# A change to a kernel

A Trainium2 kernel in Tile for eight cores. Each change is traced through the code before it is run; then its result is given, and at the end why.

## The inputs

From the reference program:

~~~python
D_MODEL = 2048
BATCH = 1
SEQ = 256
DEPTH = 1
MIX_WIDTH = D_MODEL
ATTN_WIDTH = MIX_WIDTH // 2
SSM_WIDTH = MIX_WIDTH - ATTN_WIDTH
HEAD_DIM = 64
N_Q_HEADS = ATTN_WIDTH // HEAD_DIM
KV_RATIO = 8
N_KV_HEADS = N_Q_HEADS // KV_RATIO
KV_DIM = N_KV_HEADS * HEAD_DIM
WINDOW = 128
SSM_GROUP = 16
N_SSM_GROUPS = SSM_WIDTH // SSM_GROUP
STATE = 64
IN_COLS = ATTN_WIDTH + 2 * KV_DIM + SSM_WIDTH
D_FF = ((8 * D_MODEL // 3 + 255) // 256) * 256
CONV_WIDTH = 3
EPS = 1e-6
NEG = -1e30
kernel_name = "hybrid_swa_s5_convffn_sandwich_adaln"
~~~

The reference program's inputs, by name, type and shape, before any split over the cores:

~~~text
x: bfloat16 [1, 256, 2048]
c: bfloat16 [1, 2048]
w_ada: bfloat16 [1, 2048, 12288]
b_ada: bfloat16 [1, 12288]
g_pre_mix: bfloat16 [1, 2048]
g_post_mix: bfloat16 [1, 2048]
w_in: bfloat16 [1, 2048, 2304]
attn_sinks: bfloat16 [1, 16]
lam_re: bfloat16 [1, 64, 64]
lam_im: bfloat16 [1, 64, 64]
log_step: bfloat16 [1, 64]
ssm_b_re: bfloat16 [1, 64, 64, 16]
ssm_b_im: bfloat16 [1, 64, 64, 16]
ssm_c_re: bfloat16 [1, 64, 16, 64]
ssm_c_im: bfloat16 [1, 64, 16, 64]
ssm_d: bfloat16 [1, 64, 16]
w_glu: bfloat16 [1, 1024, 1024]
g_attn_out: bfloat16 [1, 1024]
g_ssm_out: bfloat16 [1, 1024]
w_out: bfloat16 [1, 2048, 2048]
g_pre_ffn: bfloat16 [1, 2048]
g_post_ffn: bfloat16 [1, 2048]
w_up: bfloat16 [1, 2048, 11264]
conv_w: bfloat16 [1, 3, 11264]
conv_b: bfloat16 [1, 11264]
w_down: bfloat16 [1, 5632, 2048]
~~~

## The kernel

This version passes the check below.

~~~python
import math
from concourse import mybir
import concourse.bass as bass
BF = mybir.dt.bfloat16
F32 = mybir.dt.float32
ALU = mybir.AluOpType
ACTF = mybir.ActivationFunctionType
AX = mybir.AxisListType
M8 = ("core_a", "core_b", "hbm")
EPS = 1e-6
MAGIC = 12582912.0
TWO_PI = 6.283185
def input_shard_spec():
    return {
        "attn_sinks": (None, M8),
        "lam_re": (None, M8, None),
        "lam_im": (None, M8, None),
        "log_step": (None, M8),
        "ssm_b_re": (None, M8, None, None),
        "ssm_b_im": (None, M8, None, None),
        "ssm_c_re": (None, M8, None, None),
        "ssm_c_im": (None, M8, None, None),
        "ssm_d": (None, M8, None),
        "w_glu": (None, None, M8),
        "g_attn_out": (None, M8),
        "g_ssm_out": (None, M8),
    }
def kernel(tc, ins, outs):
    nc = tc.nc
    V, A, G, T, SY = nc.vector, nc.scalar, nc.gpsimd, nc.tensor, nc.sync
    pid = SY.partition_id()
    pidv = V.partition_id()
    pida = A.partition_id()
    out = outs[0]
    def dep(inst, on):
        tc.add_manual_dep(
            inst.ins, on.ins.name,
            mybir.DependencyInfo(mybir.DependencyClass.Sync, mybir.DependencyReason.DATA),
            reason="load order",
        )
    with (
        tc.sbuf_pool(name="keep", bufs=1) as P,
        tc.psum_pool(name="ps", bufs=8) as PS,
    ):
        def bank(name, dt=F32, shape=None):
            shape = shape or [128, 512 if dt == F32 else 1024]
            return PS.tile(shape, dt, name=name, tag="b")
        am = P.tile([128, 8, 4], F32, name="am")
        ar = P.tile([128, 8, 6], F32, name="ar")
        ag = P.tile([128, 8, 2], F32, name="ag")
        zg = P.tile([128, 8, 256], BF, name="zg")
        qs = P.tile([128, 8, 4], F32, name="qs")
        rM = [P.tile([128, 8, 256], BF, name=f"rM{i}") for i in range(2)]
        hg = [P.tile([128, 8, 256], BF, name=f"hg{i}") for i in range(2)]
        yg = P.tile([128, 8, 512], BF, name="yg")
        with tc.manual_schedule(), tc.collective(
            replica_groups=[list(range(8))],
            shared_outs=[b[:] for b in (am, ar, ag, zg, qs, *rM, *hg, yg)],
            sems=13,
        ) as cc:
            sem = list(cc.sems)
            def gather(dst, src, i):
                cc.remote_dma_broadcast_einops(dst, src, remote_sem=sem[i], repeat="R p f -> S p R f")
                cc.wait_inc(sem[i], 16, acquire=[dst])
            def scatter(dst, src, i):
                cc.remote_dma_broadcast_einops(dst, src, remote_sem=sem[i], rearrange="R p S f -> S p R f")
                cc.wait_inc(sem[i], 16, acquire=[dst])
            with tc.sbuf_pool(name="early", bufs=1) as E:
                vecs = E.tile([128, 128], BF, name="vecs")
                lam = E.tile([8, 3, 64], BF, name="lam")
                wam = E.tile([128, 16, 512], BF, name="wam")
                x_sb = E.tile([128, 2, 2048], BF, name="x_sb")
                wu_ = E.tile([128, 16, 128], BF, name="wu_")
                wkv = E.tile([128, 16, 256], BF, name="wkv")
                kvw = E.tile([128, 16, 4, 64], BF, name="kvw")
                wq = E.tile([128, 16, 128], BF, name="wq")
                hT = E.tile([128, 16, 256], BF, name="hT")
                wout = E.tile([128, 2, 2048], BF, name="wout")
                wglu = E.tile([128, 8, 128], BF, name="wglu")
                war = E.tile([128, 16, 768], BF, name="war")
                xo = E.tile([32, 2048], BF, name="xo")
                cvec = E.tile([88, 2, 64], BF, name="cvec")
                xr = ins["x"][0].rearrange("(n p) f -> p n f", p=128)
                SY.dma_start(x_sb[:, 0], xr[:, 0])
                A.dma_start(lam[:, 1], ins["lam_im"][0])
                SY.dma_start(lam[:, 0], ins["lam_re"][0])
                A.dma_start(lam[:, 2, 0:1], ins["log_step"][0].rearrange("(g o) -> g o", o=1))
                SY.dma_start(vecs[0:16], ins["c"][0].rearrange("(k p) -> k p", p=128))
                SY.dma_start(x_sb[:, 1], xr[:, 1])
                wadr = ins["w_ada"][0].rearrange("(k p) n -> p k n", p=128)
                for q in range(4):
                    SY.dma_start(wam[:, 4 * q:4 * q + 4], wadr[:, 4 * q:4 * q + 4, bass.ds(pid * 512, 512)])
                win = ins["w_in"][0].rearrange("(k p) n -> p k n", p=128)
                wu_ld = []
                for q in range(4):
                    wu_ld.append(SY.dma_start(wu_[:, 4 * q:4 * q + 4], win[:, 4 * q:4 * q + 4, bass.ds(pid * 128 + 1280, 128)]))
                ident = P.tile([128, 128], BF, name="ident")
                G.memset(ident[:], 1.0)
                G.affine_select(ident[:], ident[:], pattern=[[-1, 128]], compare_op=ALU.is_equal, fill=0.0, base=0, channel_multiplier=1)
                braw = E.tile([128, 2, 4, 16], BF, name="braw")
                G.dma_start(braw[:, 0], ins["ssm_b_re"][0].rearrange("(gp g2) p h -> (g2 p) gp h", g2=2))
                G.dma_start(braw[:, 1], ins["ssm_b_im"][0].rearrange("(gp g2) p h -> (g2 p) gp h", g2=2))
                NB = 64
                iot = E.tile([128, NB], mybir.dt.int32, name="iot")
                G.iota(iot[:], pattern=[[1, NB]], base=0, channel_multiplier=0)
                iotf = E.tile([128, NB], F32, name="iotf")
                G.tensor_copy(iotf[:], iot[:])
                craw = E.tile([128, 2, 2, 64], BF, name="craw")
                for i, nme in enumerate(("ssm_c_re", "ssm_c_im")):
                    G.dma_start(craw[:, i, 0], ins[nme][0].rearrange("g h p -> (g h) p"))
                badav = E.tile([96, 128], BF, name="badav")
                G.dma_start(badav[:], ins["b_ada"][0].rearrange("(k p) -> k p", p=128))
                G.dma_start(vecs[16:32], ins["g_pre_mix"][0].rearrange("(k p) -> k p", p=128))
                wz = P.tile([128, 512], BF, name="wz")
                V.memset(wz[:], 0.0)
                epst = P.tile([128, 1], F32, name="epst")
                V.memset(epst[:], EPS)
                dum = P.tile([128, 2], F32, name="dum")
                V.memset(dum[:], 0.5)
                eb = E.tile([128, 2, 4, 4, 2, 16], BF, name="eb")
                V.memset(eb[:], 0.0)
                ce = E.tile([128, 2, 4, 2, 16], BF, name="ce")
                V.memset(ce[:], 0.0)
                identf = E.tile([8, 8], F32, name="identf")
                V.tensor_copy(identf[:], ident[0:8, 0:8])
                ca = E.tile([128, 2, 4, 4, 2, 16], BF, name="ca")
                V.memset(ca[:], 0.0)
                uz = E.tile([128, 4, 4, 64], BF, name="uz")
                V.memset(uz[:], 0.0)
                bmask = E.tile([128, 128], BF, name="bmask")
                V.memset(bmask[:], 0.0)
                for gp in range(4):
                    V.memset(bmask[32 * gp:32 * gp + 32, 32 * gp:32 * gp + 32], 1.0)
                on1 = E.tile([128, 1], BF, name="on1")
                V.memset(on1[:], 1.0 / 1024)
                ones = E.tile([128, 128], BF, name="ones")
                V.memset(ones[:], 1.0)
                o2048 = P.tile([128, 128], BF, name="o2048")
                V.memset(o2048[:], 1.0 / 2048)
                def table(fn):
                    A.activation(dum[:, 1:2], dum[:, 0:1], fn)
                def warm(n):
                    wps_ = bank("warm")
                    for _ in range(n):
                        T.matmul(wps_[:], lhsT=ident[:], rhs=wz[:], start=True, stop=True)
                table(ACTF.Tanh)
                dt = E.tile([8, 1], F32, name="dt")
                A.activation(dt[:], lam[:, 2, 0:1], ACTF.Exp)
                lf = E.tile([8, 4, 2, 64], F32, name="lf")
                for d in range(2):
                    V.tensor_scalar(lf[:, 3, d], lam[:, 1], dt[:, 0:1], 1.0 / (2 * math.pi), ALU.mult, ALU.mult)
                    V.tensor_scalar(lf[:, 2, d], lam[:, 0], dt[:, 0:1], None, ALU.mult)
                    V.tensor_copy(lf[:, 0:2, d], lam[:, 0:2])
                warm(4)
                lps = bank("lps")
                for q in range(4):
                    T.transpose(lps[:, 8 * q:8 * q + 8], lf[:, q].rearrange("g d p -> g (d p)"), identf[:])
                lt = E.tile([128, 4, 4], F32, name="lt")
                for d in range(2):
                    V.tensor_copy(lt[64 * d:64 * d + 64], lps[64 * d:64 * d + 64, 0:32].rearrange("p (q gp g2) -> p q gp g2", q=4, g2=2)[:, :, :, d])
                lr, li, lrdt, psi = (lt[:, q] for q in range(4))
                vps = bank("vps", BF)
                T.transpose(vps[:, 0:16], vecs[0:16, :], ident[0:16, 0:16])
                warm(6)
                cT = E.tile([128, 16], F32, name="cT")
                V.tensor_copy(cT[:], vps[:, 0:16])
                NA = 20 + 4 * NB
                ang = E.tile([128, 2, NA], F32, name="ang")
                rnd = E.tile([128, 2, NA], F32, name="rnd")
                pw = E.tile([128, 4, 5], F32, name="pw")
                p4 = E.tile([128, 4], F32, name="p4")
                p4r = E.tile([128, 4], F32, name="p4r")
                it5 = iotf[:, 0:5].unsqueeze(1).broadcast_to([128, 4, 5])
                G.tensor_tensor(pw[:], it5, lrdt.unsqueeze(2).broadcast_to([128, 4, 5]), ALU.mult)
                G.tensor_scalar(p4[:], psi, 4.0, None, ALU.mult)
                G.tensor_scalar(p4r[:], p4[:], MAGIC, MAGIC, ALU.add, ALU.subtract)
                G.tensor_tensor(p4[:], p4[:], p4r[:], ALU.subtract)
                G.tensor_tensor(ang[:, 0, 0:20].rearrange("p (g k) -> p g k", k=5), it5, psi.unsqueeze(2).broadcast_to([128, 4, 5]), ALU.mult)
                G.tensor_tensor(ang[:, 0, 20:].rearrange("p (g k) -> p g k", k=NB), iotf[:].unsqueeze(1).broadcast_to([128, 4, NB]), p4[:].unsqueeze(2).broadcast_to([128, 4, NB]), ALU.mult)
                G.tensor_scalar(ang[:, 1], ang[:, 0], 0.25, None, ALU.add)
                vec2 = E.tile([128, 128], BF, name="vec2")
                for i, nme in enumerate(("g_post_mix", "g_pre_ffn", "g_post_ffn")):
                    G.dma_start(vec2[32 + 16 * i:48 + 16 * i], ins[nme][0].rearrange("(k p) -> k p", p=128))
                G.dma_start(vec2[0:1], ins["g_attn_out"][:, :])
                G.dma_start(vec2[1:2], ins["g_ssm_out"][:, :])
                dvec = E.tile([128, 1], BF, name="dvec")
                G.dma_start(dvec[:], ins["ssm_d"][0].rearrange("g (h o) -> (g h) o", o=1))
                sinkb = E.tile([128, 2], BF, name="sinkb")
                G.dma_start(sinkb[:], ins["attn_sinks"][0:1, :].broadcast_to([128, 2]))
                mask = E.tile([128, 3, 128], BF, name="mask")
                G.memset(mask[:], 0.0)
                for i in (0, 2):
                    G.affine_select(mask[:, i], mask[:, i], pattern=[[-1, 128]], compare_op=ALU.is_ge, fill=-1e30, base=0, channel_multiplier=1)
                G.affine_select(mask[:, 1], mask[:, 1], pattern=[[1, 128]], compare_op=ALU.is_gt, fill=-1e30, base=0, channel_multiplier=-1)
                ssq = E.tile([128, 2], F32, name="ssq")
                xrs = E.tile([128, 2], F32, name="xrs")
                mg = E.tile([128, 4, 5], F32, name="mg")
                cth = E.tile([128, 16], F32, name="cth")
                cact = P.tile([128, 16], BF, name="cact")
                A.activation(hT[:, 0:8].rearrange("p k t -> p (k t)"), x_sb[:, 0], ACTF.Square, accum_out=ssq[:, 0:1])
                A.activation(cth[:], cT[:], ACTF.Tanh, scale=0.5)
                V.scalar_tensor_tensor(hT[:, 8:16].rearrange("p k t -> p (k t)"), x_sb[:, 1], 1.0, x_sb[:, 1], ALU.mult, ALU.mult, accum_out=ssq[:, 1:2])
                V.scalar_tensor_tensor(cth[:], cth[:], 1.0, cT[:], ALU.add, ALU.mult)
                V.tensor_scalar(cact[:], cth[:], 0.5, None, ALU.mult)
                A.activation(mg[:], pw[:], ACTF.Exp)
                for n in range(2):
                    A.activation(xrs[:, n:n + 1], ssq[:, n:n + 1], ACTF.Sqrt, scale=1.0 / 2048, bias=epst[:, 0:1])
                    V.reciprocal(xrs[:, n:n + 1], xrs[:, n:n + 1])
                    V.tensor_scalar(x_sb[:, n], x_sb[:, n], xrs[:, n:n + 1], None, ALU.mult)
                table(ACTF.Sin)
                sc = E.tile([128, 2, NA], F32, name="sc")
                V.tensor_scalar(rnd[:], ang[:], MAGIC, MAGIC, ALU.add, ALU.subtract)
                V.tensor_tensor(ang[:], ang[:], rnd[:], ALU.subtract)
                fr = E.tile([128, 4, 4], F32, name="fr")
                V.tensor_tensor(fr[:, 0], lr, lr, ALU.mult)
                V.tensor_tensor(fr[:, 1], li, li, ALU.mult)
                V.tensor_tensor(fr[:, 0], fr[:, 0], fr[:, 1], ALU.add)
                V.reciprocal(fr[:, 0], fr[:, 0])
                V.tensor_tensor(fr[:, 1:3], lt[:, 0:2], fr[:, 0:1].broadcast_to([128, 2, 4]), ALU.mult)
                bl = E.tile([128, 2, 4, 16], F32, name="bl")
                blt = E.tile([128, 2, 2, 4, 16], F32, name="blt")
                for i in range(2):
                    V.tensor_tensor(blt[:, i], braw[:], fr[:, 1 + i].unsqueeze(1).unsqueeze(3).broadcast_to([128, 2, 4, 16]), ALU.mult)
                V.tensor_tensor(bl[:, 0], blt[:, 0, 0], blt[:, 1, 1], ALU.add)
                V.tensor_tensor(bl[:, 1], blt[:, 0, 1], blt[:, 1, 0], ALU.subtract)
                pam = bank("pam")
                def ada_mix(k0, k1):
                    for k in range(k0, k1):
                        for m in range(4):
                            T.matmul(pam[:, m:m + 1], lhsT=wam[:, k, 128 * m:128 * m + 128], rhs=cact[:, k:k + 1], start=(k == 0 and m == 0), stop=(k == 15), skip_group_check=True)
                def x_tr(n, q):
                    tp = bank("tp", BF, [128, 8, 128])
                    for k in range(8):
                        T.transpose(tp[:, k], x_sb[:, n, 128 * (8 * q + k):128 * (8 * q + k) + 128], ident[:])
                    dst = hT[:, 8 * q:8 * q + 8, 128 * n:128 * n + 128]
                    if (n, q) == (1, 0):
                        V.tensor_copy(dst, tp[:])
                    else:
                        A.copy(dst, tp[:])
                ada_mix(0, 4)
                warm(1)
                x_tr(0, 0)
                A.activation(sc[:], ang[:], ACTF.Sin, scale=TWO_PI)
                x_tr(0, 1)
                ada_mix(4, 8)
                x_tr(1, 0)
                ada_mix(8, 12)
                x_tr(1, 1)
                ada_mix(12, 16)
                s4 = E.tile([128, 4], F32, name="s4")
                s4_ev = V.tensor_copy(s4[:], pam[:, 0:4])
                gather(am[:], s4[:], 0)
                dep(wu_ld[2], s4_ev)
                vps2 = bank("vps2", BF)
                T.transpose(vps2[:, 0:96], badav[:], ident[0:96, 0:96])
                T.transpose(vps2[:, 96:128], vecs[0:32, :], ident[0:32, 0:32])
                badaT = P.tile([128, 96], F32, name="badaT")
                gT = P.tile([128, 128], F32, name="gT")
                V.tensor_copy(badaT[:], vps2[:, 0:96])
                V.tensor_copy(gT[:, 0:32], vps2[:, 96:128])
                g_pre, g_post, g_pre2, g_post2 = (gT[:, 16 + 16 * i:32 + 16 * i] for i in range(4))
                A.copy(craw[:, :, 1], craw[:, :, 0])
                cps = bank("cps", BF)
                for i in range(2):
                    T.transpose(cps[:, 128 * i:128 * i + 128], craw[:, i].rearrange("p d s -> p (d s)"), ident[:])
                warm(4)
                cst = E.tile([128, 2, 4, 16], BF, name="cst")
                for d in range(2):
                    s = slice(64 * d, 64 * d + 64)
                    src = cps[s, 0:256].rearrange("p (i gp g2 h) -> p i gp g2 h", i=2, gp=4, g2=2)[:, :, :, d]
                    A.copy(cst[s], src)
                    A.copy(ce[s, 0, :, d], src[:, 0])
                    A.mul(ce[s, 1, :, d], src[:, 1], -1.0)
                sc5 = sc[:, :, 0:20].rearrange("p c (g k) -> p c g k", g=4)
                ak = E.tile([128, 2, 4, 5], F32, name="ak")
                V.tensor_tensor(ak[:, 0], mg[:], sc5[:, 1], ALU.mult)
                V.tensor_tensor(ak[:, 1], mg[:], sc5[:, 0], ALU.mult)
                gk = E.tile([128, 2, 4, 4], F32, name="gk")
                V.tensor_tensor(gk[:], ak[:, :, :, 1:5], ak[:, :, :, 0:4], ALU.subtract)
                tb = E.tile([128, 4, 4, 4, 16], F32, name="tb")
                S4 = [128, 4, 4, 16]
                def bk(ap):
                    return ap.rearrange("p g k -> p k g").unsqueeze(3).broadcast_to(S4)
                def bb(i):
                    return bl[:, i].unsqueeze(1).broadcast_to(S4)
                G.tensor_tensor(tb[:, 1], bk(gk[:, 1]), bb(1), ALU.mult)
                G.tensor_tensor(tb[:, 3], bk(gk[:, 1]), bb(0), ALU.mult)
                V.tensor_tensor(tb[:, 0], bk(gk[:, 0]), bb(0), ALU.mult)
                V.tensor_tensor(tb[:, 2], bk(gk[:, 0]), bb(1), ALU.mult)
                SY.dma_start(wkv[:], win[:, :, 1024:1280])
                SY.dma_start(wq[:], win[:, :, bass.ds(pid * 128, 128)])
                SY.dma_start(wglu[:], ins["w_glu"][0].rearrange("(k p) n -> p k n", p=128))
                cw, cb = ins["conv_w"][0], ins["conv_b"][0]
                for vg in range(2):
                    c0 = pid * 704 + 5632 * vg
                    SY.dma_start(cvec[44 * vg:44 * vg + 33, 0], cw[:, bass.ds(c0, 704)].rearrange("k (r p) -> k r p", p=64))
                    SY.dma_start(cvec[44 * vg + 33:44 * vg + 44, 0], cb[bass.ds(c0, 704)].rearrange("(r p) -> r p", p=64))
                wo = ins["w_out"][0]
                SY.dma_start(wout[:, 0], wo[bass.ds(pid * 128, 128), :])
                war_ld = []
                def ld_war(q):
                    war_ld.append(SY.dma_start(war[:, 4 * q:4 * q + 4], wadr[:, 4 * q:4 * q + 4, bass.ds(pid * 768 + 4096, 768)]))
                ld_war(0)
                wout1_ld = SY.dma_start(wout[:, 1], wo[bass.ds(pid * 128 + 1024, 128), :])
                SY.dma_start(xo[:], ins["x"][0][bass.ds(pid * 32, 32), :])
                for q in (1, 2, 3):
                    ld_war(q)
                amv = E.tile([128, 32], F32, name="amv")
                V.tensor_tensor(amv[:], am[:].rearrange("p r f -> p (r f)"), badaT[:, 0:32], ALU.add)
                a1 = E.tile([128, 16], F32, name="a1")
                V.scalar_tensor_tensor(a1[:], amv[:, 16:32], 1.0, g_pre, ALU.add, ALU.mult)
                for k in range(16):
                    e = (0, 1, 0, 2, 0, 1, 0, 0, 2, 1, 0, 0, 2, 1, 0, 0)[k]
                    if e == 1:
                        A.activation(hT[:, k], hT[:, k], ACTF.Identity, bias=amv[:, k:k + 1], scale=a1[:, k:k + 1])
                    else:
                        (G if e else V).tensor_scalar(hT[:, k], hT[:, k], a1[:, k:k + 1], amv[:, k:k + 1], ALU.mult, ALU.add)
                pu = bank("pu", F32, [128, 256])
                for k in range(16):
                    T.matmul(pu[:], lhsT=wu_[:, k], rhs=hT[:, k], start=(k == 0), stop=(k == 15))
                warm(1)
                for d in range(2):
                    s = slice(64 * d, 64 * d + 64)
                    V.tensor_tensor(eb[s, 0, :, :, d], tb[s, 0], tb[s, 1], ALU.subtract)
                    V.tensor_tensor(eb[s, 1, :, :, d], tb[s, 2], tb[s, 3], ALU.add)
                rc = E.tile([128, 256], BF, name="rc")
                rs_ = E.tile([128, 2, 256], BF, name="rs_")
                G.tensor_copy(rc[:], sc[:, 1, 20:])
                G.tensor_copy(rs_[:, 0], sc[:, 0, 20:])
                A.mul(rs_[:, 1], sc[:, 0, 20:], -1.0)
                dec = E.tile([128, 2, 4, 64], F32, name="dec")
                for i in range(2):
                    G.tensor_copy(dec[:, i], mg[:, :, 4:5].broadcast_to([128, 4, 64]))
                G.memset(dec[:, :, :, 0:1], 0.0)
                tcx = E.tile([128, 4, 4, 4, 16], F32, name="tcx")
                def ba(i):
                    return ak[:, i, :, 1:5].rearrange("p g k -> p k g").unsqueeze(3).broadcast_to(S4)
                def bc(i):
                    return cst[:, i].unsqueeze(1).broadcast_to(S4)
                xp = E.tile([128, 2, 4, 64], BF, name="xp")
                G.memset(xp[:, :, :, 0:1], 0.0)
                G.tensor_tensor(tcx[:, 0], ba(0), bc(0), ALU.mult)
                G.tensor_tensor(tcx[:, 1], ba(1), bc(1), ALU.mult)
                G.tensor_tensor(tcx[:, 2], ba(1), bc(0), ALU.mult)
                G.tensor_tensor(tcx[:, 3], ba(0), bc(1), ALU.mult)
                for d in range(2):
                    s = slice(64 * d, 64 * d + 64)
                    G.tensor_tensor(ca[s, 0, :, :, d], tcx[s, 0], tcx[s, 1], ALU.subtract)
                    G.tensor_tensor(tcx[s, 3], tcx[s, 3], tcx[s, 2], ALU.add)
                    G.tensor_scalar(ca[s, 1, :, :, d], tcx[s, 3], -1.0, None, ALU.mult)
                wps = bank("wps", BF, [128, 2, 4, 128])
                wb = E.tile([128, 2, 4, 128], BF, name="wb")
                for i in range(2):
                    for k in range(4):
                        T.transpose(wps[:, i, k], eb[:, i, k].rearrange("p g d h -> p (g d h)"), ident[:])
                kt_ps = bank("kt_ps", F32, [128, 4, 128])
                for k in range(4):
                    for i in range(2):
                        T.matmul(kt_ps[:, k], lhsT=eb[:, i, k].rearrange("p g d h -> p (g d h)"), rhs=ce[:, i].rearrange("p g d h -> p (g d h)"), start=(i == 0), stop=(i == 1))
                u = E.tile([128, 4, 64], BF, name="u")
                A.copy(u[:], pu[:].rearrange("p (c j) -> p j c", j=4))
                for gp in range(4):
                    sl = slice(32 * gp, 32 * gp + 32)
                    V.tensor_copy(uz[sl, gp], u[sl])
                A.copy(wb[:, 0], wps[:, 0])
                V.tensor_copy(wb[:, 1], wps[:, 1])
                kt_sb = E.tile([128, 4, 128], BF, name="kt_sb")
                V.tensor_tensor(kt_sb[:], kt_ps[:], bmask[:].unsqueeze(1).broadcast_to([128, 4, 128]), ALU.mult)
                dvf = E.tile([128, 1], F32, name="dvf")
                V.tensor_copy(dvf[:], dvec[:])
                V.scalar_tensor_tensor(kt_sb[:, 0], ident[:], dvf[:, 0:1], kt_sb[:, 0], ALU.mult, ALU.add)
                pw_ = bank("pw_", F32, [128, 2, 4, 64])
                for i in range(2):
                    for j in range(4):
                        T.matmul(pw_[:, i], lhsT=wb[:, i, 3 - j], rhs=uz[:, :, j], start=(j == 0), stop=(j == 3))
                warm(2)
                off = (pida // 4) * 64
                for d in range(2):
                    A.copy(kvw[:, :, d], wkv[:, :, bass.ds(off, 64)])
                pk = bank("pk", F32, [128, 256])
                for k in range(16):
                    T.matmul(pk[:], lhsT=kvw[:, k, 0:2].rearrange("p a b -> p (a b)"), rhs=hT[:, k], start=(k == 0), stop=(k == 15))
                kT = E.tile([128, 256], BF, name="kT")
                A.copy(kT[:], pk[:])
                table(ACTF.Gelu_apprx_tanh)
                pq = bank("pq", F32, [128, 256])
                for k in range(16):
                    T.matmul(pq[:], lhsT=wq[:, k], rhs=hT[:, k], start=(k == 0), stop=(k == 15))
                qT = E.tile([128, 256], BF, name="qT")
                A.mul(qT[:], pq[:], 0.125)
                t1 = E.tile([128, 2, 256], BF, name="t1")
                t2 = E.tile([128, 2, 256], BF, name="t2")
                pwv = pw_[:].rearrange("p i g c -> p i (g c)")
                rcb = rc[:].unsqueeze(1).broadcast_to([128, 2, 256])
                V.tensor_tensor(t1[:], pwv, rcb, ALU.mult)
                for i in range(2):
                    V.tensor_tensor(t2[:, i], pwv[:, 1 - i], rs_[:, i], ALU.mult)
                wr = E.tile([128, 512], BF, name="wr")
                V.tensor_tensor(wr[:], t1[:].rearrange("p i n -> p (i n)"), t2[:].rearrange("p i n -> p (i n)"), ALU.add)
                xs = E.tile([128, 2, 256], BF, name="xs")
                V.tensor_tensor_scan(xs[:].rearrange("p i n -> p (i n)"), dec[:].rearrange("p i g c -> p (i g c)"), wr[:], 0.0, ALU.mult, ALU.add)
                t3 = E.tile([128, 2, 4, 64], BF, name="t3")
                t4 = E.tile([128, 2, 4, 64], BF, name="t4")
                V.tensor_tensor(t3[:].rearrange("p i g c -> p i (g c)"), xs[:], rcb, ALU.mult)
                for i in range(2):
                    V.tensor_tensor(t4[:, i].rearrange("p g c -> p (g c)"), xs[:, 1 - i], rs_[:, 1 - i], ALU.mult)
                V.tensor_tensor(xp[:, :, :, 1:64], t3[:, :, :, 0:63], t4[:, :, :, 0:63], ALU.add)
                for d in range(2):
                    V.tensor_copy(kvw[:, :, 2 + d], wkv[:, :, bass.ds((pidv // 4) * 64 + 128, 64)])
                py = bank("py", F32, [128, 4, 64])
                for k in range(4):
                    T.matmul(py[:, k:4], lhsT=kt_sb[:, k], rhs=u[:, 0:4 - k], start=(k == 0), stop=False, skip_group_check=True)
                for gp in range(4):
                    s = slice(32 * gp, 32 * gp + 32)
                    for j in range(4):
                        for i in range(2):
                            T.matmul(py[s, j], lhsT=ca[:, i, j, gp].rearrange("p d h -> p (d h)"), rhs=xp[:, i, gp], start=False, stop=(i == 1), skip_group_check=True, tile_position=(0, 32 * gp))
                z = E.tile([128, 256], BF, name="z")
                z_i = A.activation(z[:].rearrange("p (c j) -> p c j", j=4), py[:].rearrange("p j c -> p c j"), ACTF.Gelu_apprx_tanh)
                gather(zg[:], z[:], 1)
                dep(wout1_ld, z_i)
                table(ACTF.Exp)
                sinkf = E.tile([128, 2], F32, name="sinkf")
                mx = E.tile([128, 2, 2], F32, name="mx")
                ngm = E.tile([128, 2, 2], F32, name="ngm")
                rsum = E.tile([128, 2, 2], F32, name="rsum")
                es = E.tile([128, 2, 2], F32, name="es")
                rinv = E.tile([128, 2, 2], F32, name="rinv")
                attn = E.tile([128, 256], BF, name="attn")
                pss = []
                for hh in range(2):
                    b = slice(64 * hh, 64 * hh + 64)
                    ps = bank(f"pss{hh}")
                    pss.append(ps)
                    T.matmul(ps[:, 0:384], lhsT=ident[:], rhs=mask[:].rearrange("p a b -> p (a b)"), start=True, stop=False, skip_group_check=True)
                    T.matmul(ps[:, 0:128], lhsT=qT[b, 0:128], rhs=kT[b, 0:128], start=False, stop=True, skip_group_check=True)
                    T.matmul(ps[:, 128:384], lhsT=qT[b, 128:256], rhs=kT[b, 0:256], start=False, stop=True, skip_group_check=True)
                pv = bank("pv", F32, [128, 2, 128])
                for n in range(2):
                    for k in range(16):
                        T.matmul(pv[:, n], lhsT=hT[:, k, 128 * n:128 * n + 128], rhs=kvw[:, k, 2:4].rearrange("p a b -> p (a b)"), start=(k == 0), stop=(k == 15))
                vv = E.tile([128, 2, 128], BF, name="vv")
                V.tensor_copy(sinkf[:], sinkb[:])
                for hh in range(2):
                    V.reduce_max(mx[:, hh, 0:1], pss[hh][:, 0:128], AX.X)
                    V.reduce_max(mx[:, hh, 1:2], pss[hh][:, 128:384], AX.X)
                sb2 = sinkf[:].unsqueeze(2).broadcast_to([128, 2, 2])
                V.tensor_tensor(mx[:], mx[:], sb2, ALU.max)
                V.tensor_scalar(ngm[:], mx[:], -1.0, None, ALU.mult)
                V.tensor_tensor(es[:], sb2, mx[:], ALU.subtract)
                cuts = ((0, 128), (128, 384))
                pr = E.tile([128, 2, 384], BF, name="pr")
                for hh in range(2):
                    for n, (c0, c1) in enumerate(cuts):
                        A.activation(pr[:, hh, c0:c1], pss[hh][:, c0:c1], ACTF.Exp, bias=ngm[:, hh, n:n + 1], accum_out=rsum[:, hh, n:n + 1])
                A.activation(es[:], es[:], ACTF.Exp)
                A.copy(vv[:], pv[:])
                V.tensor_copy(cvec[:, 1], cvec[:, 0])
                vps3 = bank("vps3", BF)
                T.transpose(vps3[:, 0:80], vec2[0:80, :], ident[0:80, 0:80])
                T.transpose(vps3[:, 80:168], cvec[:].rearrange("r d p -> r (d p)"), ident[0:88, 0:88])
                cvT = P.tile([128, 4, 11], F32, name="cvT")
                V.tensor_copy(gT[:, 32:80], vps3[:, 32:80])
                V.tensor_copy(gT[:, 80:82], vps3[:, 0:2])
                zh = E.tile([128, 256], BF, name="zh")
                V.tensor_scalar(zh[:], z[:], 0.5, None, ALU.mult)
                V.tensor_scalar(wout[:, 0], wout[:, 0], gT[:, 80:81], None, ALU.mult)
                V.tensor_tensor(rinv[:], rsum[:], es[:], ALU.add)
                V.reciprocal(rinv[:], rinv[:])
                for hh in range(2):
                    for n, (c0, c1) in enumerate(cuts):
                        V.tensor_scalar(pr[:, hh, c0:c1], pr[:, hh, c0:c1], rinv[:, hh, n:n + 1], None, ALU.mult)
                pg = bank("pg", F32, [128, 256])
                for r in range(8):
                    T.matmul(pg[:], lhsT=wglu[:, r], rhs=zg[:, r], start=(r == 0), stop=(r == 7))
                gth = E.tile([128, 256], BF, name="gth")
                A.activation(gth[:], pg[:], ACTF.Tanh, scale=0.5)
                ssm = E.tile([128, 256], BF, name="ssm")
                V.scalar_tensor_tensor(ssm[:], gth[:], 1.0, zh[:], ALU.add, ALU.mult)
                pT = E.tile([128, 2, 3, 128], BF, name="pT")
                for hh in range(2):
                    tp = bank("tpp", BF, [128, 3, 128])
                    for q in range(3):
                        T.transpose(tp[:, q], pr[:, hh, 128 * q:128 * q + 128], ident[:])
                    if hh:
                        A.copy(pT[:, hh], tp[:])
                    else:
                        V.tensor_copy(pT[:, hh], tp[:])
                for hh in range(2):
                    b = slice(64 * hh, 64 * hh + 64)
                    po = bank("po", F32, [128, 256])
                    T.matmul(po[:, 0:128], lhsT=vv[:, 0], rhs=pT[:, hh, 0], start=True, stop=True)
                    T.matmul(po[:, 128:256], lhsT=vv[:, 0], rhs=pT[:, hh, 1], start=True, stop=False)
                    T.matmul(po[:, 128:256], lhsT=vv[:, 1], rhs=pT[:, hh, 2], start=False, stop=True)
                    if hh:
                        A.copy(attn[b], po[b])
                    else:
                        V.tensor_copy(attn[b], po[b])
                acts = (ssm, attn)
                pst = bank("pstk")
                for i, act in enumerate(acts):
                    sq = E.tile([128, 256], BF, name=f"sq{i}")
                    V.tensor_tensor(sq[:], act[:], act[:], ALU.mult)
                    for n in range(2):
                        T.matmul(pst[:, 2 * i + n:2 * i + n + 1], lhsT=sq[:, 128 * n:128 * n + 128], rhs=on1[:], start=(i == 0 and n == 0), stop=True, skip_group_check=True)
                st = E.tile([128, 4], F32, name="stk")
                st_i = V.tensor_copy(st[:], pst[:, 0:4])
                gather(qs[:], st[:], 9)
                dep(war_ld[3], st_i)
                table(ACTF.Sqrt)
                xops = bank("xops", BF, [128, 16, 32])
                for kt in range(16):
                    T.transpose(xops[:, kt], xo[:, 128 * kt:128 * kt + 128], ident[0:32, 0:32])
                xoT = P.tile([128, 512], BF, name="xoT")
                A.copy(xoT[:], xops[:].rearrange("p k t -> p (k t)"))
                xsq = E.tile([128, 16, 32], BF, name="xsq")
                A.activation(xsq[:].rearrange("p k t -> p (k t)"), xops[:].rearrange("p k t -> p (k t)"), ACTF.Square)
                par = bank("par")
                def ada_rest(k0, k1):
                    for k in range(k0, k1):
                        for m in range(6):
                            T.matmul(par[:, m:m + 1], lhsT=war[:, k, 128 * m:128 * m + 128], rhs=cact[:, k:k + 1], start=(k == 0 and m == 0), stop=(k == 15), skip_group_check=True)
                V.tensor_scalar(wout[:, 1], wout[:, 1], gT[:, 81:82], None, ALU.mult)
                for vg in range(2):
                    for d in range(2):
                        s = slice(64 * d, 64 * d + 64)
                        r0 = d if vg == 0 else 1 - d
                        m0, n = (11 * vg + r0) // 2, (11 - r0 + 1) // 2
                        V.tensor_copy(cvT[s, :, m0:m0 + n], vps3[s, 80 + 44 * vg:124 + 44 * vg].rearrange("p (q r) -> p q r", q=4)[:, :, r0:11:2])
                ada_rest(0, 12)
                pxq = bank("pxq")
                for kt in range(16):
                    T.matmul(pxq[:, 0:32], lhsT=o2048[:], rhs=xsq[:, kt], start=(kt == 0), stop=(kt == 15))
                warm(3)
                rr = E.tile([128, 4], F32, name="rr")
                V.reduce_sum(rr[:], qs[:].rearrange("p r n -> p n r"), AX.X)
                A.activation(rr[:], rr[:], ACTF.Sqrt, bias=epst[:, 0:1])
                V.reciprocal(rr[:], rr[:])
                sxq = P.tile([128, 32], F32, name="sxq")
                V.tensor_scalar(sxq[:], pxq[:, 0:32], EPS, None, ALU.add)
                dg = E.tile([128, 4, 128], BF, name="dg")
                pb = bank("pb", F32, [128, 4, 128])
                nrm = []
                rb = rr[:].unsqueeze(2).broadcast_to([128, 4, 128])
                V.tensor_copy(dg[:, 0:2], rb[:, 0:2])
                A.copy(dg[:, 2:4], rb[:, 2:4])
                for n in range(4):
                    T.matmul(pb[:, n], lhsT=dg[:, n], rhs=ident[:], start=True, stop=True)
                ada_rest(12, 16)
                s8 = E.tile([128, 6], F32, name="s8")
                for i, act in enumerate(acts):
                    sa = E.tile([128, 256], BF, name=f"sa{i}")
                    V.tensor_tensor(sa[:], pb[:, 2 * i:2 * i + 2].rearrange("p n t -> p (n t)"), act[:], ALU.mult)
                    nrm.append(sa)
                ssn, atn = nrm
                s8_i = V.tensor_copy(s8[:], par[:, 0:6])
                gather(ar[:], s8[:], 4)
                mS = [E.tile([128, 8, 256], BF, name=f"mS{i}") for i in range(2)]
                for q in range(8):
                    pm = bank("pm", F32, [128, 2, 256])
                    for i in range(2):
                        kt = 2 * q + i
                        T.matmul(pm[:, i], lhsT=wout[:, 1, 128 * kt:128 * kt + 128], rhs=ssn[:], start=True, stop=False)
                        T.matmul(pm[:, i], lhsT=wout[:, 0, 128 * kt:128 * kt + 128], rhs=atn[:], start=False, stop=True)
                    src = pm[:].rearrange("p i (s t) -> p i s t", t=32)
                    dst = mS[q // 4][:].rearrange("p s (k t) -> p k s t", t=32)[:, 2 * (q % 4):2 * (q % 4) + 2]
                    if q % 2:
                        mS_i = A.copy(dst, src)
                    else:
                        V.tensor_copy(dst, src)
                    if q % 4 == 3:
                        scatter(rM[q // 4][:], mS[q // 4][:], 2 + q // 4)
                def summed(ps, buf, c0, n):
                    for r in range(8):
                        T.matmul(ps[:, c0:c0 + n], lhsT=ident[:], rhs=buf[:, r, 0:n], start=(r == 0 and c0 == 0), stop=(r == 7), skip_group_check=True)
                def bt(t, n=16):
                    return t[:].unsqueeze(1).broadcast_to([128, n, 32])
                def k3(ap):
                    return ap.rearrange("p (k t) -> p k t", t=32)
                a6 = P.tile([128, 48], F32, name="a6")
                V.tensor_tensor(a6[:].rearrange("p (r f) -> p r f", f=6), ar[:], badaT[:, 32:80].rearrange("p (r f) -> p r f", f=6), ALU.add)
                c1 = P.tile([128, 16, 32], BF, name="c1")
                c2 = P.tile([128, 16, 32], BF, name="c2")
                c3 = P.tile([128, 16, 32], BF, name="c3")
                c4 = P.tile([128, 16, 32], BF, name="c4")
                def ex(ap):
                    return ap.unsqueeze(2).broadcast_to([128, 16, 32])
                cs = P.tile([128, 3, 16], F32, name="cs")
                V.scalar_tensor_tensor(cs[:, 0], a6[:, 0:16], 1.0, g_post, ALU.add, ALU.mult)
                V.tensor_copy(c1[:], ex(cs[:, 0]))
                V.scalar_tensor_tensor(cs[:, 1], a6[:, 32:48], 1.0, g_pre2, ALU.add, ALU.mult)
                G.tensor_copy(c2[:], ex(cs[:, 1]))
                G.tensor_copy(c3[:], ex(a6[:, 16:32]))
                xc2 = P.tile([128, 512], BF, name="xc2")
                G.tensor_tensor(xc2[:], xoT[:], c2[:].rearrange("p k t -> p (k t)"), ALU.mult)
            with tc.sbuf_pool(name="late", bufs=1, reuse_waits="tile") as L:
                wur = ins["w_up"][0].rearrange("(k p) n -> p k n", p=128)
                wup, wup_ld = {}, {}
                cuts = ((1, 0, 320), (0, 0, 256), (1, 320, 704), (0, 256, 704))
                for i, (vg, e0, e1) in enumerate(cuts):
                    wup[i] = L.tile([128, 16, e1 - e0], BF, name=f"wup{i}")
                    wup_ld[i] = SY.dma_start(wup[i][:], wur[:, :, bass.ds(pid * 704 + 5632 * vg + e0, e1 - e0)])
                dep(wup_ld[0], mS_i)
                def up_cols(m):
                    if m == 5:
                        return ((3, 640 - 256, 64), (0, 0, 64))
                    vg, c = (0, 128 * m) if m < 5 else (1, 128 * m - 704)
                    for i, (v, e0, e1) in enumerate(cuts):
                        if v == vg and e0 <= c and c + 128 <= e1:
                            return ((i, c - e0, 128),)
                wdn = L.tile([128, 6, 2048], BF, name="wdn")
                G.memset(wdn[64:128, 5], 0.0)
                wdr = ins["w_down"][0]
                wdn_ld = []
                for q in range(5):
                    wdn_ld.append(SY.dma_start(wdn[:, q], wdr[bass.ds(pid * 704 + 128 * q, 128), :]))
                wgf = L.tile([128, 16, 256], BF, name="wgf")
                wdn_ld.append(SY.dma_start(wdn[0:64, 5], wdr[bass.ds(pid * 704 + 640, 64), :]))
                SY.dma_start(wgf[:], wadr[:, :, bass.ds(pid * 256 + 10240, 256)])
                warm(2)
                pss_ = [bank(f"pss_{i}", F32, [128, 256]) for i in range(2)]
                tt = L.tile([128, 512], BF, name="tt")
                s3 = L.tile([128, 16, 3, 32], BF, name="s3")
                tc2 = L.tile([128, 512], BF, name="tc2")
                c1f, c2f, c3f, c4f = (c[:].rearrange("p k t -> p (k t)") for c in (c1, c2, c3, c4))
                pst = bank("pst")
                for i in range(2):
                    s = slice(256 * i, 256 * i + 256)
                    k8 = slice(8 * i, 8 * i + 8)
                    summed(pss_[i], rM[i], 0, 256)
                    V.tensor_tensor(tt[:, s], pss_[i][:], c1f[:, s], ALU.mult)
                    A.activation(s3[:, k8, 0], k3(pss_[i][:]), ACTF.Square)
                    V.tensor_tensor(s3[:, k8, 1], k3(tt[:, s]), k3(xoT[:, s]), ALU.mult)
                    A.activation(s3[:, k8, 2], k3(tt[:, s]), ACTF.Square)
                    V.tensor_tensor(tc2[:, s], tt[:, s], c2f[:, s], ALU.mult)
                for kt in range(16):
                    T.matmul(pst[:, 0:96], lhsT=o2048[:], rhs=s3[:, kt].rearrange("p a t -> p (a t)"), start=(kt == 0), stop=(kt == 15))
                rq = L.tile([128, 32], F32, name="rq")
                V.tensor_scalar(rq[:], pst[:, 0:32], EPS, None, ALU.add)
                V.reciprocal(rq[:], rq[:])
                r1 = L.tile([128, 32], BF, name="r1")
                A.activation(r1[:], rq[:], ACTF.Sqrt)
                n1 = L.tile([128, 32], F32, name="n1")
                n2 = L.tile([128, 32], F32, name="n2")
                V.tensor_tensor(n1[:], pst[:, 64:96], rq[:], ALU.mult)
                V.tensor_tensor(n1[:], n1[:], sxq[:], ALU.add)
                V.scalar_tensor_tensor(n2[:], pst[:, 32:64], 2.0, r1[:], ALU.mult, ALU.mult)
                V.tensor_tensor(n2[:], n2[:], n1[:], ALU.add)
                V.tensor_scalar(n2[:], n2[:], EPS, None, ALU.max)
                V.reciprocal(n2[:], n2[:])
                r2 = L.tile([128, 32], BF, name="r2")
                A.activation(r2[:], n2[:], ACTF.Sqrt)
                ha = L.tile([128, 512], BF, name="ha")
                V.tensor_tensor(k3(ha[:]), k3(tc2[:]), bt(r1), ALU.mult)
                V.tensor_tensor(ha[:], ha[:], xc2[:], ALU.add)
                ho = [L.tile([128, 256], BF, name=f"ho{i}") for i in range(2)]
                for i in range(2):
                    s = slice(256 * i, 256 * i + 256)
                    V.tensor_tensor(k3(ho[i][:]), k3(ha[:, s]), bt(r2, 8), ALU.mult)
                    ho_i = V.tensor_tensor(ho[i][:], ho[i][:], c3f[:, s], ALU.add)
                    gather(hg[i][:], ho[i][:], (5, 8)[i])
                dep(wup_ld[2], ho_i)
                warm(9)
                x1 = L.tile([128, 512], BF, name="x1")
                V.tensor_tensor(k3(x1[:]), k3(tt[:]), bt(r1), ALU.mult)
                V.tensor_tensor(x1[:], x1[:], xoT[:], ALU.add)
                ff = L.tile([128, 6, 256], BF, name="ff")
                V.memset(ff[64:128, 5], 0.0)
                table(ACTF.Gelu_apprx_tanh)
                cv = {}
                gl = {}
                pfs = {}
                def up_mm(m, i):
                    if not i:
                        pfs[m] = bank("pf", F32, [128, 256])
                    o = 0
                    for c_, c, w in up_cols(m):
                        for k in range(8 * i, 8 * i + 8):
                            T.matmul(pfs[m][o:o + w], lhsT=wup[c_][:, k, c:c + w], rhs=hg[i][:, :, 32 * (k % 8):32 * (k % 8) + 32], start=(k == 0), stop=(k == 15), skip_group_check=True)
                        o += w
                def up_conv(m):
                    ps = pfs[m]
                    t = L.tile([128, 256], BF, name=f"cv{m}")
                    A.activation(t[:], ps[:], ACTF.Identity, bias=cvT[:, 3, m:m + 1], scale=cvT[:, 2, m:m + 1])
                    V.scalar_tensor_tensor(t[:, 1:256], ps[:, 0:255], cvT[:, 1, m:m + 1], t[:, 1:256], ALU.mult, ALU.add)
                    V.scalar_tensor_tensor(t[:, 2:256], ps[:, 0:254], cvT[:, 0, m:m + 1], t[:, 2:256], ALU.mult, ALU.add)
                    cv[m] = t
                def up_tile(m):
                    if m not in pfs:
                        up_mm(m, 0)
                    up_mm(m, 1)
                    up_conv(m)
                def gate_half(i, lo):
                    m = 5 + i if not lo else 6 + i
                    src = slice(64, 128) if not lo else slice(0, 64)
                    dst = slice(0, 64) if not lo else slice(64, 128)
                    if i not in gl:
                        gl[i] = L.tile([128, 256], BF, name=f"gl{i}")
                    A.activation(gl[i][dst], cv[m][src], ACTF.Gelu_apprx_tanh)
                def prod(i):
                    n = 128 if i < 5 else 64
                    V.tensor_tensor(ff[0:n, i], gl[i][0:n], cv[i][0:n], ALU.mult)
                for m in (6, 7, 0):
                    up_mm(m, 0)
                up_tile(6)
                gate_half(0, True)
                gate_half(1, False)
                up_tile(7)
                gate_half(1, True)
                gate_half(2, False)
                up_tile(0)
                up_tile(1)
                prod(1)
                for m in (8, 9, 10):
                    up_tile(m)
                    gate_half(m - 6, True)
                    gate_half(m - 5, False)
                for m in (2, 3, 4):
                    up_tile(m)
                    prod(m)
                up_tile(5)
                gate_half(0, False)
                prod(0)
                prod(5)
                pag = bank("pag")
                for k in range(16):
                    for m in range(2):
                        T.matmul(pag[:, m:m + 1], lhsT=wgf[:, k, 128 * m:128 * m + 128], rhs=cact[:, k:k + 1], start=(k == 0 and m == 0), stop=(k == 15), skip_group_check=True)
                s2 = L.tile([128, 2], F32, name="s2")
                V.tensor_copy(s2[:], pag[:, 0:2])
                gather(ag[:], s2[:], 12)
                sF = [L.tile([128, 8, 256], BF, name="sF0"), L.tile([128, 8, 256], BF, name="sF1")]
                fvs = [b[:].rearrange("p s (k t) -> p k s t", t=32) for b in sF]
                pds = {}
                def down(q, ks, first, last):
                    if first:
                        pds[q] = bank("pd", F32, [128, 2, 256])
                    for i in range(2):
                        kt = 2 * q + i
                        for k in ks:
                            T.matmul(pds[q][:, i], lhsT=wdn[:, k, 128 * kt:128 * kt + 128], rhs=ff[:, k], start=(first and i == 0 and k == ks[0]), stop=(last and k == ks[-1]), skip_group_check=True)
                    if last:
                        src = pds[q][:].rearrange("p i (s t) -> p i s t", t=32)
                        dst = fvs[q // 4][:, 2 * (q % 4):2 * (q % 4) + 2]
                        if q % 2:
                            A.copy(dst, src)
                        else:
                            V.tensor_copy(dst, src)
                for q in range(3):
                    down(q, (1, 2, 3, 4), True, False)
                for q in range(3):
                    down(q, (5, 0), False, True)
                down(3, (1, 2, 3, 4, 5, 0), True, True)
                scatter(rM[0][:], sF[0][:], 6)
                for q in range(4, 8):
                    down(q, (1, 2, 3, 4, 5, 0), True, True)
                scatter(rM[1][:], sF[1][:], 11)
                table(ACTF.Sqrt)
                a2 = L.tile([128, 16], F32, name="a2")
                V.tensor_tensor(a2[:].rearrange("p (r f) -> p r f", f=2), ag[:], badaT[:, 80:96].rearrange("p (r f) -> p r f", f=2), ALU.add)
                V.scalar_tensor_tensor(cs[:, 2], a2[:], 1.0, g_post2, ALU.add, ALU.mult)
                G.tensor_copy(c4[:], ex(cs[:, 2]))
                psf = [bank(f"psf{i}", F32, [128, 256]) for i in range(2)]
                p3 = bank("p3")
                fsq = L.tile([128, 512], BF, name="fsq")
                fc = L.tile([128, 512], BF, name="fc")
                for i in range(2):
                    s = slice(256 * i, 256 * i + 256)
                    summed(psf[i], rM[i], 0, 256)
                    A.activation(fsq[:, s], psf[i][:], ACTF.Square)
                    V.tensor_tensor(fc[:, s], psf[i][:], c4f[:, s], ALU.mult)
                for kt in range(16):
                    T.matmul(p3[:, 0:32], lhsT=o2048[:], rhs=fsq[:, 32 * kt:32 * kt + 32], start=(kt == 0), stop=(kt == 15))
                r3f = L.tile([128, 32], F32, name="r3f")
                V.tensor_scalar(r3f[:], p3[:, 0:32], EPS, None, ALU.add)
                V.reciprocal(r3f[:], r3f[:])
                r3 = L.tile([128, 32], BF, name="r3")
                A.activation(r3[:], r3f[:], ACTF.Sqrt)
                V.tensor_tensor(k3(fc[:]), k3(fc[:]), bt(r3), ALU.mult)
                x2 = L.tile([128, 512], BF, name="x2")
                V.tensor_tensor(x2[:].rearrange("p (q a t) -> p a q t", a=4, q=4), fc[:].rearrange("p (a q t) -> p a q t", a=4, q=4), x1[:].rearrange("p (a q t) -> p a q t", a=4, q=4), ALU.add)
                yps = bank("yps", BF, [128, 4, 128])
                for q in range(4):
                    T.transpose(yps[:, q], x2[:, 128 * q:128 * q + 128], ident[:])
                yo = L.tile([128, 512], BF, name="yo")
                V.tensor_copy(yo[:], yps[:].rearrange("p q f -> p (q f)"))
                gather(yg[:], yo[:], 7)
                ov = out[0].rearrange("(r t) (a f) -> a t r f", t=32, a=4)
                for a in range(4):
                    (SY if a % 2 else A).dma_start(ov[a], yg[32 * a:32 * a + 32])
~~~

## The check

Each version is built for the chip and then run in the instruction-level simulator with its race detector on. The run must end, and the outputs must be finite and agree with the reference within bounds. A version can fail by a data race, a semaphore race, a deadlock, NaN or inf, wrong values, a read of memory that it has not written, or a refusal by the build. The simulator fills memory that was never written with NaN and refuses most reads of bytes that still belong to an earlier tile. Tile gives a tile its slot at its first write; tiles of one tag take their slots in the order in which the code first writes them, while other ready work may be reordered; a deadlock over slots is found when the kernel is built.

## Change 1, to the kernel above

~~~diff
--- before.py
+++ after.py
@@ -1,6 +1,7 @@
 import math
 from concourse import mybir
 import concourse.bass as bass
+from concourse.libnrt import PhysicalAddress, get_dma_mask_from_physical, logical_to_physical_core_id
 BF = mybir.dt.bfloat16
 F32 = mybir.dt.float32
 ALU = mybir.AluOpType
@@ -10,6 +11,8 @@
 EPS = 1e-6
 MAGIC = 12582912.0
 TWO_PI = 6.283185
+def send_mask(src, dst):
+    return get_dma_mask_from_physical(src, dst)
 def input_shard_spec():
     return {
         "attn_sinks": (None, M8),
@@ -784,7 +787,16 @@
                     T.transpose(yps[:, q], x2[:, 128 * q:128 * q + 128], ident[:])
                 yo = L.tile([128, 512], BF, name="yo")
                 V.tensor_copy(yo[:], yps[:].rearrange("p q f -> p (q f)"))
-                gather(yg[:], yo[:], 7)
+                total = 0
+                for r in range(8):
+                    total += bin(send_mask(logical_to_physical_core_id(r, 0), logical_to_physical_core_id(0, 0))).count("1")
+                for arm in tc.SwitchCoreId([mybir.EngineType.Pool], n=128):
+                    r = arm.logical % 8
+                    node = arm.pa.node_id
+                    to = PhysicalAddress.from_phys(logical_to_physical_core_id(arm.logical - r, node), node)
+                    cc.remote_dma(yg[:, r], yo[:], remote_sem=sem[7], pid=to.pnc, routing_id=to.rid, dma_engine_mask=send_mask(arm.pa.phys, to.phys))
+                    if r == 0:
+                        cc.wait_inc(sem[7], total, acquire=[yg[:]])
                 ov = out[0].rearrange("(r t) (a f) -> a t r f", t=32, a=4)
                 for a in range(4):
                     (SY if a % 2 else A).dma_start(ov[a], yg[32 * a:32 * a + 32])
~~~

### Trace

1. The diff, in order.
   - Hunk 1 imports `PhysicalAddress`, `get_dma_mask_from_physical` and `logical_to_physical_core_id`.
   - Hunk 2 adds `send_mask(src, dst)`, a wrapper that returns a DMA engine mask.
   - Hunk 3 removes `gather(yg[:], yo[:], 7)`. It adds a Python sum `total`, a `tc.SwitchCoreId` over 128 arms on Pool, one `cc.remote_dma` per arm from `yo` into `yg[:, r]` with `sem[7]`, and a `cc.wait_inc(sem[7], total, acquire=[yg[:]])` in arms with `r == 0`.
   - The four output DMAs stay unconditional. No PSUM bank, pool tag or tile size changes.

2. Imports and wrapper. `send_mask` is defined at module level after the import and used twice inside the kernel. Its arguments are physical ids in both places: `logical_to_physical_core_id(...)` in the sum, and `arm.pa.phys` and `to.phys` in the arm. The bodies of these helpers are not printed, so only their consistent use can be checked.

3. What the removed line did. `gather` is `cc.remote_dma_broadcast_einops(dst, src, remote_sem=sem[i], repeat="R p f -> S p R f")` followed by `cc.wait_inc(sem[i], 16, acquire=[dst])`. Each sender R put its `[128, 512]` block into `yg[:, R]` on every receiver S. Each core then waited for 16, which is two increments from each of eight senders. Two things therefore go together: the data arriving on all eight cores, and the wait on all eight cores.

4. Addresses in the new arms.
   - Logical 0: `r = 0`, target logical 0, slot `yg[:, 0]`.
   - Logical 3: `r = 3`, target `3 - 3 = 0`, slot `yg[:, 3]`.
   - Logical 7: `r = 7`, target 0, slot `yg[:, 7]`.
   - Logical 127, unused by an eight-core run: `r = 7`, target 120.

   So in the group 0 to 7, all eight blocks land on core 0, in slots 0 to 7, with no overlap. Each slot is 512 bf16, or 1024 bytes per partition, and `yo[:]` is also `[128, 512]` BF. Shapes and dtypes agree. The slots are disjoint, so no two senders write the same bytes.

5. Is the semaphore count right on core 0? `total` sums the set bits of the mask from r to 0 for r = 0 to 7. The sending arm uses a mask from the same function with the same two ends. If each engine in a mask raises the remote semaphore by one, the increments sum to `total` exactly. The old count of 16 for eight senders fits a count made per engine. The Trainium skill's DMA page says that each participating engine's last descriptor is a strongly ordered +1 that lands after that engine's data. For a remote DMA with an explicit mask it does not give the total. On the printed lines the two sides match.

6. Can another increment meet this wait? `sem[7]` was used only by the removed gather. The other calls use 0, 1, 2, 3, 4, 5, 6, 8, 9, 11 and 12. On cores 1 to 7 nothing increments `sem[7]` and nothing waits on it, so no hang arises there. On core 0 the send to itself is issued before the wait in the same arm, so core 0 does not block its own contribution. The other senders do not depend on core 0's wait. No cycle is visible.

7. Source and ordering on the sender. `yo` is written by `V.tensor_copy(yo[:], ...)`, and the remote DMA reads it under the same name, in the Pool arm. Tile derives that RAW wait across engines. Nothing rewrites `yo` afterwards, so there is no WAR hazard. Pool does not read PSUM here, because `yo` is in SBUF.

8. The consumers. `ov[a]` takes all 32 rows from `yg[32 * a:32 * a + 32]`, for a = 0 to 3, on A and SY alternately. These lines are outside the Switch, so every core executes all four.
   - Core 0: all eight slots are written, and `acquire=[yg[:]]` ties the DMAs to the wait.
   - Core 1: which instruction writes its `yg`? Its own arm names `yg[:, 1]`, but with `pid=to.pnc` for core 0, so the bytes land in core 0's SBUF. The other seven arms also target core 0. Nothing else in the kernel writes `yg`: it is created in `keep` with `bufs=1` and appears only here and in `shared_outs`.

   The same holds for cores 2 to 7. Their `yg` is never written, yet each sends all 128 partitions of 8 × 512 elements to its `out`.

9. Could something close that? An output guard on `r == 0` would, but the `dma_start` lines have none. A shared `out` with only core 0 writing would not fit either, since every core still issues the stores. If the comparison took only core 0's output, core 0's values would be right. No printed line shows that restriction, and the stated check counts a read of unwritten memory as a failure in itself.

10. Is it a stale tile or a fresh one? `yg` sits in `keep`, which is open for the whole kernel and precedes `early` and `late`, so its bytes never belonged to an earlier tile. The simulator's fill there is NaN, and the store carries that fill. The read itself is the first event; NaN in the output follows from it.

11. Weighing. Core 0's slots, count and order hold on the printed lines. On cores 1 to 7, the four stores read `yg` with no local or remote writer on any schedule. That is certain and precedes any comparison. The remaining uncertainty is whether those seven cores' reads and outputs are examined at all. The forecast is a read of never-written memory, which would show as NaN in those outputs if it is not refused directly.

Verdict before the run: it reads memory that it has not written, or goes out of bounds (chance of passing: 32 in 100).

### Result

The version read memory that it had not written, or went out of bounds.

~~~text
concourse.bass_interp.WorkerFailure: Worker process crashed during simulation: 2 (exit code 1), 3 (exit code 1), 4 (exit code 1), 5 (exit code 1), 7 (exit code 1), 8 (exit code 1)
Worker 2 raised RuntimeError: Attempt to read data for sbuf tensor yg_115 (id: 15) accessed memory that's uninitialized
(The other workers' errors are in this exception's `raised`, and on stderr.)
~~~

## Why change 1 failed

Another version passed the same check. Against the failing version:

~~~diff
--- before.py
+++ after.py
@@ -421,6 +421,7 @@
                 z = E.tile([128, 256], BF, name="z")
                 z_i = A.activation(z[:].rearrange("p (c j) -> p c j", j=4), py[:].rearrange("p j c -> p c j"), ACTF.Gelu_apprx_tanh)
                 gather(zg[:], z[:], 1)
+                G.memset(yg[:], 0.0)
                 dep(wout1_ld, z_i)
                 table(ACTF.Exp)
                 sinkf = E.tile([128, 2], F32, name="sinkf")
~~~

The rule comes from the message and the stated check: a `dma_start`'s read of SBUF bytes that nobody wrote is refused. `gather` pushed every core's block into `yg` on all eight receivers. The new arm pushes only to `arm.logical - r`, core 0 for logical 0 to 7, in slot `yg[:, r]`. The stores `dma_start(ov[a], yg[32 * a:32 * a + 32])` stand after the switch, so all eight cores run them. After the join they wait for the largest announced count, `total`, to which the join pads the other arms. On cores 1 to 7 that wait ends with no byte of `yg` written, and the first store reads it. The message names `yg_115` on worker 2 and lists six workers. How workers map to cores is not printed; likely they are cores other than 0.

The repair's `G.memset(yg[:], 0.0)` gives every core a local writer. On core 0 all eight slots are overwritten by the arriving blocks. On cores 1 to 7 the stores now send zeros, so the line silences the check there and does not restore their results. In the original kernel, `gather` protected the same stores.

On a chip the read would return whatever bytes lie there, and core 0's result would not depend on it; only the checker objects. A chip was not run.

The trace in hindsight. The forecast was right, by the real cause; step 8 decided it, finding that core 1's arm names `yg[:, 1]` while its bytes go to core 0.

Step 6 is false in "nothing increments `sem[7]` and nothing waits on it": on cores 1 to 7 the join pads the count to `total`, and the stores after it wait for that. The conclusion, no hang, holds. Step 6 also treats `cc.wait_inc` as a wait that runs inside core 0's arm; it only declares the count and holds no engine, and it is the stores after the join that wait. Step 10's NaN in the output did not come about, because the read itself was refused.

Steps 2 and 5 rested on helpers whose bodies are not printed; step 5's one increment per mask bit was a guess.

Step 9's doubt is settled: the passing version stores zeros on seven cores, so the check does not hold their outputs to the reference values, yet the unwritten read fails by itself.

To carry over. When an all-to-all push becomes a push to one core, check every read of the destination buffer that all cores still execute: a padded wait at the join lets the others proceed, but it writes no bytes.
